# A change to a kernel

A Trainium2 kernel in Tile. Each change is traced through the code before it is run; then its result is given, and at the end why.

## The inputs

From the reference program:

~~~python
D_MODEL = 1024
BATCH = 1
SEQ = 256
DEPTH = 1
MLA_HEADS = 8
MLA_NOPE = 64
MLA_ROPE = 32
MLA_V = 64
Q_LORA = 256
KV_LORA = 128
ROPE_THETA = 10000.0
ATTN_Q_BLOCK = 128
MOBA_HEADS = 8
MOBA_HD = 64
MOBA_BLOCK = 256
MOBA_TOPK = 3
MOBA_Q_CHUNK = 16
D_FF = 2816
CONV_W = 3
MIX_W = MLA_HEADS * MLA_V + MOBA_HEADS * MOBA_HD
MOBA_W = MOBA_HEADS * MOBA_HD
IN_COLS = Q_LORA + KV_LORA + MLA_ROPE + 3 * MOBA_W
SPLITS = [Q_LORA, Q_LORA + KV_LORA, Q_LORA + KV_LORA + MLA_ROPE,
          Q_LORA + KV_LORA + MLA_ROPE + MOBA_W, Q_LORA + KV_LORA + MLA_ROPE + 2 * MOBA_W]
EPS = 1e-5
kernel_name = "hymba_mla_moba_deepnorm_convffn"
_first_inputs = setup_inputs
_narrow_inputs = setup_inputs
~~~

The reference program's inputs, by name, type and shape:

~~~text
x: float32 [1, 256, 1024]
w_in: float32 [1, 1024, 1952]
q_norm_g: float32 [1, 256]
w_uq: float32 [1, 256, 768]
kv_norm_g: float32 [1, 128]
w_ukv: float32 [1, 128, 1024]
w_o: float32 [1, 1024, 1024]
ln1_g: float32 [1, 1024]
ln1_b: float32 [1, 1024]
w_up: float32 [1, 1024, 5632]
conv_w: float32 [1, 3, 5632]
conv_b: float32 [1, 5632]
w_down: float32 [1, 2816, 1024]
ln2_g: float32 [1, 1024]
ln2_b: float32 [1, 1024]
~~~

## The kernel

This version passes the check below.

~~~python
from contextlib import ExitStack, nullcontext
import numpy as np
import concourse.bass as bass
import concourse.tile as tile
from concourse import mybir
from concourse._compat import with_exitstack
F32 = mybir.dt.float32
F32R = mybir.dt.float32r
AF = mybir.ActivationFunctionType
ALU = mybir.AluOpType
P = 128
S = 256
D = 1024
NT = S // P
KT = D // P
QL, KVL, RO, NOPE, VD, H = 256, 128, 32, 64, 64, 8
QKD = NOPE + RO
HD = 64
NC0 = QL + KVL + RO
FF = 2816
NF = FF // P
HALF = 512
EPS = 1e-5
ALPHA = 2.0 ** 0.25
NEG = -1.0e30
CH = 1024
C_CHUNKS = ((0, 1), (1, 2), (3, 2), (5, 2), (7, 1))
V_CHUNKS = ((0, 2), (2, 2), (4, 2), (6, 2))
TURN_AFTER = 4
LAG = 2
BEFORE = 2
A0, A4 = 2, 0
WARM = (6, 5)
WARM_NARROW = 3
HELD = 6
HALVES = ((0, 512), (512, 512))
COLS = ((HALVES, HALVES), (HALVES, ((0, 512), (512, 256), (768, 256))))
ATTW_BUFS = 2
FILL = (8000, 1500, 1500, 1700)
EARLY = 1
NARROW = 1
RES = 8
RAW_BUFS, HI_BUFS, LO_BUFS = 7, 7, 7
@with_exitstack
def layer_kernel(ctx: ExitStack, tc: tile.TileContext, a, out):
    nc = tc.nc
    const = ctx.enter_context(tc.tile_pool(name="const", bufs=1))
    raws = ctx.enter_context(tc.tile_pool(name="raws", bufs=RAW_BUFS))
    his = ctx.enter_context(tc.tile_pool(name="his", bufs=HI_BUFS))
    los = ctx.enter_context(tc.tile_pool(name="los", bufs=LO_BUFS))
    acts = ctx.enter_context(tc.tile_pool(name="acts", bufs=1))
    ps_acc = ctx.enter_context(tc.tile_pool(name="ps_acc", bufs=4, space=bass.MemoryType.PSUM))
    ps_wk = ctx.enter_context(tc.tile_pool(name="ps_wk", bufs=4, space=bass.MemoryType.PSUM))
    def acc_tile(name):
        return ps_acc.tile([P, HALF], F32, tag="acc", name=name)
    def wk_tile(name):
        return ps_wk.tile([P, HALF], F32, tag="wk", name=name)
    def row_tiles(name, i):
        tiles = {}
        for t in range(NT):
            for c, (o, n) in enumerate(COLS[i][t]):
                tiles[t, o] = wk_tile(f"{name}{t}{o}") if c == 2 else acc_tile(f"{name}{t}{o}")
        return tiles
    def load(src, n, name):
        raw = raws.tile([P, CH], F32, tag="raw", name="r_" + name)
        load.last = nc.sync.dma_start(raw[:, :n], src)
        return raw
    def split(raw, n, name, hi=None, lo=None, parts=1):
        if hi is None:
            hi = his.tile([P, CH], F32R, tag="hi", name="h_" + name)
            lo = los.tile([P, CH], F32R, tag="lo", name="l_" + name)
        for i in range(parts):
            c = slice(i * n // parts, (i + 1) * n // parts)
            nc.scalar.copy(hi[:, c], raw[:, c])
            nc.vector.tensor_sub(lo[:, c], raw[:, c], hi[:, c].bitcast(F32))
        return hi, lo
    def load_split(src, n, name, parts=1):
        return split(load(src, n, name), n, name, parts=parts)
    zero = const.tile([P, P], F32, name="zero")
    nc.vector.memset(zero, 0.0)
    def keep_warm(n, name, cols=P):
        warm = wk_tile(name)
        for _ in range(n):
            tc.keep_in_program_order(nc.tensor.matmul(warm[:, :cols], zero, zero[:, :cols], start=True, stop=True))
    keep_warm(WARM[0], "warm0")
    keep_warm(WARM_NARROW, "warm0n", P // 2)
    tabs = const.tile([P, 4], F32, name="tabs")
    def preload(func, i, after=None):
        with tc.issue_after(after.ins) if after else nullcontext():
            nc.scalar.activation(tabs[:, i:i + 1], zero[:, 0:1], func)
    preload(AF.Sqrt, 0)
    att = tc.tile_pool(name="att", bufs=1)
    att_pool = att.__enter__()
    w2 = tc.tile_pool(name="attw", bufs=ATTW_BUFS)
    attw = w2.__enter__()
    sm = tc.tile_pool(name="attsm", bufs=6)
    attsm = sm.__enter__()
    xraw = att_pool.tile([P, KT, S], F32, tag="m8b", name="xraw")
    x2 = acts.tile([P, KT, 2, S], F32R, tag="x", name="x2")
    xhi, xlo = x2[:, :, 0, :], x2[:, :, 1, :]
    wc = {}
    for k0, n in C_CHUNKS:
        ks = slice(k0, k0 + n)
        nc.sync.dma_start(xraw[:, ks, :], a["xT"][:, ks, :])
        wr = load(a["w_c"][:, k0 * NC0:(k0 + n) * NC0], n * NC0, f"wc{k0}")
        hi, lo = his.tile([P, CH], F32R, tag="hi", name=f"h_wc{k0}"), los.tile([P, CH], F32R, tag="lo", name=f"l_wc{k0}")
        for j in range(n):
            k, o = k0 + j, slice(j * NC0, (j + 1) * NC0)
            split(xraw[:, k, :], S, f"x{k}", xhi[:, k, :], xlo[:, k, :])
            split(wr[:, o], NC0, f"wc{k}", hi[:, o], lo[:, o])
            wc[k] = hi, lo, j * NC0
    dist = att_pool.tile([P, 3 * P], F32, name="dist")
    nc.gpsimd.iota(dist[:, 0:P], pattern=[[-1, P]], base=0, channel_multiplier=1,
                   allow_small_or_imprecise_dtypes=True)
    nc.gpsimd.iota(dist[:, P:], pattern=[[-1, 2 * P]], base=P, channel_multiplier=1,
                   allow_small_or_imprecise_dtypes=True)
    mask = att_pool.tile([P, 3 * P], F32, name="mask")
    nc.gpsimd.memset(mask, 0.0)
    for t in (mask, dist):
        fill = NEG if t is not dist else -NEG
        nc.gpsimd.affine_select(t[:, 0:P], t[:, 0:P], pattern=[[-1, P]], compare_op=ALU.is_ge,
                                fill=fill, base=0, channel_multiplier=1)
        nc.gpsimd.affine_select(t[:, P:], t[:, P:], pattern=[[-1, 2 * P]], compare_op=ALU.is_ge,
                                fill=fill, base=P, channel_multiplier=1)
    ident = const.tile([P, P], F32, name="ident")
    nc.gpsimd.memset(ident, 0.0)
    nc.gpsimd.affine_select(ident, ident, pattern=[[-1, P]], compare_op=ALU.not_equal, fill=1.0,
                            base=0, channel_multiplier=1)
    vecs = const.tile([P, 19], F32, name="vecs")
    nc.gpsimd.dma_start(vecs, a["vecs"])
    cw = const.tile([P, 2 * NF, 4], F32, name="cw")
    rt = const.tile([P, 2, NT, RO // 2], F32, name="rt")
    nc.gpsimd.dma_start(rt, a["rope"])
    qtab = const.tile([P, 2, S], F32, name="qtab")
    epsc = const.tile([P, 1], F32, name="epsc")
    nc.gpsimd.memset(epsc, EPS)
    qg, kvg = vecs[:, 0:2], vecs[:, 2:3]
    g1T, b1T = vecs[:, 3:11], vecs[:, 11:19]
    MSC = HD ** -0.5
    def alibi(h):
        tab = attw.tile([P, 3 * P], F32, tag="tab", name=f"tab{h}")
        slope = 2.0 ** (-8.0 * (h + 1) / H)
        nc.gpsimd.tensor_scalar(tab, dist, -slope / MSC, None, op0=ALU.mult)
        return tab
    pc = [acc_tile(f"pc{t}") for t in range(NT)]
    for k in range(KT):
        hi, lo, o = wc[k]
        for t in range(NT):
            tk = slice(t * P, (t + 1) * P)
            nc.tensor.matmul(pc[t][:, :NC0], xhi[:, k, tk], hi[:, o:o + NC0], start=(k == 0), stop=False)
            nc.tensor.matmul(pc[t][:, :NC0], xhi[:, k, tk], lo[:, o:o + NC0], start=False, stop=False)
            nc.tensor.matmul(pc[t][:, :NC0], xlo[:, k, tk], hi[:, o:o + NC0], start=False, stop=(k == KT - 1))
    kr = att_pool.tile([P, NT, RO], F32, name="kr")
    ccn = att_pool.tile([P, 2 * NT * (QL + KVL)], F32, tag="m8a", name="ccn")
    NCC = NT * (QL + KVL)
    cn = ccn[:, :NCC].rearrange("p (t c) -> p t c", t=NT)
    junk = att_pool.tile([P, QL + KVL], F32, name="junk")
    ss = att_pool.tile([P, NT, 2], F32, name="ss")
    for t in range(NT):
        nc.scalar.copy(kr[:, t, :], pc[t][:, QL + KVL:NC0])
        for j, (o, n) in enumerate(((0, QL), (QL, KVL))):
            nc.scalar.activation(junk[:, o:o + n], pc[t][:, o:o + n], AF.Square, accum_out=ss[:, t, j:j + 1])
            root = nc.scalar.activation(ss[:, t, j:j + 1], ss[:, t, j:j + 1], AF.Sqrt, bias=epsc, scale=1.0 / n)
            nc.vector.reciprocal(ss[:, t, j:j + 1], ss[:, t, j:j + 1])
            nc.vector.tensor_scalar(cn[:, t, o:o + n], pc[t][:, o:o + n], ss[:, t, j:j + 1], None, op0=ALU.mult)
    preload(AF.Exp, 1, after=root)
    hf = RO // 2
    k1, k2 = kr[:, :, :hf], kr[:, :, hf:]
    cos, sin = rt[:, 0], rt[:, 1]
    rtmp = att_pool.tile([P, 4, NT, hf], F32, name="rtmp")
    krr = att_pool.tile([P, NT, 1, RO], F32, name="krr")
    kr4 = att_pool.tile([P, NT, 4, RO], F32, name="kr4")
    for i, (u, v) in enumerate(((k1, cos), (k2, sin), (k1, sin), (k2, cos))):
        nc.gpsimd.tensor_tensor(rtmp[:, i], u, v, op=ALU.mult)
    nc.gpsimd.tensor_tensor(krr[:, :, 0, :hf], rtmp[:, 0], rtmp[:, 1], op=ALU.subtract)
    nc.gpsimd.tensor_tensor(krr[:, :, 0, hf:], rtmp[:, 2], rtmp[:, 3], op=ALU.add)
    nc.gpsimd.tensor_copy(kr4, krr.to_broadcast([P, NT, 4, RO]))
    v_a = att_pool.tile([P, NT, H // 2, 3, VD], F32, name="v_a")
    v_b = att_pool.tile([P, NT, H // 2, 3, VD], F32, name="v_b")
    for v in (v_a, v_b):
        nc.gpsimd.memset(v[:, :, :, 1, :], 0.0)
    NB = (QL + KVL) // P
    cT = ccn[:, NCC:].rearrange("p (b t) -> p b t", b=NB)
    chl = att_pool.tile([P, 2, NB, S], F32R, name="chl")
    chi, clo = chl[:, 0], chl[:, 1]
    def turn_latents():
        for b0 in range(0, NB, 2):
            pt = wk_tile(f"pct{b0}")
            for b in range(b0, min(b0 + 2, NB)):
                for t in range(NT):
                    o = (b - b0) * S + t * P
                    tc.keep_in_program_order(nc.tensor.transpose(pt[:, o:o + P], cn[:, t, b * P:(b + 1) * P], ident))
                g = qg[:, b:b + 1] if b < 2 else kvg
                nc.vector.tensor_scalar(cT[:, b, :], pt[:, (b - b0) * S:(b - b0 + 1) * S], g, None, op0=ALU.mult)
        nc.scalar.copy(chi, cT)
        nc.vector.tensor_sub(clo, cT, chi.bitcast(F32))
    pv = [acc_tile(f"pv{t}") for t in range(NT)]
    for k0, n in V_CHUNKS:
        hi, lo = load_split(a["w_v"][:, k0 * HALF:(k0 + n) * HALF], n * HALF, f"wv{k0}", parts=n)
        for k in range(k0, k0 + n):
            o = (k - k0) * HALF
            for t in range(NT):
                tk = slice(t * P, (t + 1) * P)
                for i, (st, mv) in enumerate(((xhi, hi), (xhi, lo), (xlo, hi))):
                    tc.keep_in_program_order(nc.tensor.matmul(pv[t], st[:, k, tk], mv[:, o:o + HALF],
                                                              start=(k == 0 and i == 0), stop=(k == KT - 1 and i == 2)))
            if k == TURN_AFTER:
                turn_latents()
    for t in range(NT):
        nc.scalar.copy(v_b[:, t, :, 0:3:2, :], pv[t].rearrange("p (h j c) -> p h j c", j=2, c=VD))
    with tc.issue_after(load.last.ins):
        nc.sync.dma_start(qtab, a["qtab"])
        nc.sync.dma_start(cw, a["cw"])
    qT = att_pool.tile([P, H, S], F32, tag="m8a", name="qT")
    kT = att_pool.tile([P, 2, H // 2, S], F32, tag="m8b", name="kT")
    uq = [load_split(a["w_uq"][k], H * P, f"wuq{k}") for k in range(2)]
    ukv = load_split(a["w_ukv"], CH, "wukv")
    def key_rows():
        pkr = wk_tile("pkr")
        for t in range(NT):
            nc.tensor.transpose(pkr[:, t * P:(t + 1) * P], kr4[:, t].rearrange("p r c -> p (r c)"), ident)
        ksb = att_pool.tile([P, 1, S], F32, name="ksb")
        nc.scalar.copy(ksb[:, 0, :], pkr[:, :S])
        for j, rows in enumerate((slice(NOPE, P), slice(0, NOPE))):
            nc.gpsimd.tensor_copy(kT[rows, j], ksb[rows].to_broadcast([NOPE, H // 2, S]))
    pinned = False
    def mm(*args, **kw):
        ins = nc.tensor.matmul(*args, **kw)
        return tc.keep_in_program_order(ins) if pinned else ins
    def gen_k(pr):
        hi, lo = ukv
        pk = acc_tile(f"pk{pr}")
        for i in range(2):
            ks = slice((pr + i) * P, (pr + i + 1) * P)
            o = pk[:, i * S:(i + 1) * S]
            mm(o, hi[:, ks], chi[:, 2, :], start=True, stop=False)
            yield S
            mm(o, lo[:, ks], chi[:, 2, :], start=False, stop=False)
            yield S
            mm(o, hi[:, ks], clo[:, 2, :], start=False, stop=True)
            yield S
        for j in range(2):
            rows = slice(j * NOPE, (j + 1) * NOPE)
            nc.scalar.copy(kT[rows, j, pr:pr + 2, :].rearrange("p h t -> p (h t)"), pk[rows, :])
    def gen_q(pr):
        pq = acc_tile(f"pq{pr}")
        for j in range(2):
            o = pq[:, j * S:(j + 1) * S]
            hs = slice((2 * pr + j) * P, (2 * pr + j + 1) * P)
            for k in range(2):
                hi, lo = uq[k]
                mm(o, hi[:, hs], chi[:, k, :], start=(k == 0), stop=False)
                yield S
                mm(o, lo[:, hs], chi[:, k, :], start=False, stop=False)
                yield S
                mm(o, hi[:, hs], clo[:, k, :], start=False, stop=(k == 1))
                yield S
        nc.vector.tensor_tensor(qT[:, 2 * pr:2 * pr + 2, :], pq.rearrange("p (h t) -> p h t", h=2), qtab, op=ALU.mult)
    def gen_va(t):
        tk = slice(t * P, (t + 1) * P)
        hi, lo = ukv
        pk = acc_tile(f"pva{t}")
        mm(pk, chi[:, 2, tk], hi[:, HALF:], start=True, stop=False)
        yield HALF
        mm(pk, chi[:, 2, tk], lo[:, HALF:], start=False, stop=False)
        yield HALF
        mm(pk, clo[:, 2, tk], hi[:, HALF:], start=False, stop=True)
        yield HALF
        nc.scalar.copy(v_a[:, t, :, 0:3:2, :], pk.rearrange("p (h j c) -> p h j c", j=2, c=VD))
    aThi = att_pool.tile([P, KT, S], F32R, name="aThi")
    aTlo = att_pool.tile([P, KT, S], F32R, name="aTlo")
    def softmax(psc, tab, scale, name):
        s = attw.tile([P, 3 * P], F32, tag="s", name="s" + name)
        st = attsm.tile([P, 8], F32, tag="st", name="st" + name)
        for j, sl in ((0, slice(0, P)), (1, slice(P, 3 * P))):
            nc.vector.tensor_tensor_reduce(s[:, sl], psc[:, sl], tab[:, sl], scale=-scale, scalar=3.0e38,
                                           op0=ALU.add, op1=ALU.min, accum_out=st[:, j:j + 1])
        for j, sl in ((0, slice(0, P)), (1, slice(P, 3 * P))):
            nc.scalar.activation(s[:, sl], s[:, sl], AF.Exp, bias=st[:, j:j + 1], scale=-1.0,
                                 accum_out=st[:, 4 + j:5 + j])
        nc.vector.reciprocal(st[:, 6:8], st[:, 4:6])
        p = attw.tile([P, 3 * P], F32, tag="p", name="p" + name)
        for j, sl in ((0, slice(0, P)), (1, slice(P, 3 * P))):
            nc.vector.tensor_scalar(p[:, sl], s[:, sl], st[:, 6 + j:7 + j], None, op0=ALU.mult)
        return p
    def finish_pair(po, i):
        nc.scalar.copy(aThi[:, i, :], po[:, :S])
        nc.vector.tensor_sub(aTlo[:, i, :], po[:, :S], aThi[:, i, :].bitcast(F32))
    qz = att_pool.tile([P, H, S], F32, name="qz")
    for j in range(2):
        nc.gpsimd.memset(qz[(1 - j) * HD:(2 - j) * HD, j::2, :], 0.0)
    kb = att_pool.tile([P, H // 2, S], F32, name="kb")
    po2 = wk_tile("po2").rearrange("p (b t) -> p b t", b=2)
    NP = H // 2
    class Head:
        def __init__(self, i):
            self.i, self.h, self.b = i, i % H, i >= H
            self.pr, self.j = self.h // 2, self.h % 2
            self.name = f"{'ab'[self.b]}{self.h}"
        def scores(self):
            pr, j = self.pr, self.j
            if self.b:
                q, k, tab, scale = qz[:, self.h, :], kb[:, pr, :], alibi(self.h), MSC
            else:
                q, k, tab, scale = qT[:, self.h, :], kT[:, j, pr, :], mask, QKD ** -0.5
            self.ps = wk_tile("sc" + self.name)
            mm(self.ps[:, 0:P], q[:, 0:P], k[:, 0:P], start=True, stop=True)
            mm(self.ps[:, P:3 * P], q[:, P:S], k, start=True, stop=True)
            self.p = softmax(self.ps, tab, scale, self.name)
        def transposes(self):
            for c in range(3):
                cs = slice(c * P, (c + 1) * P)
                tc.keep_in_program_order(nc.tensor.transpose(self.ps[:, cs], self.p[:, cs], ident))
            self.pT = attw.tile([P, 3 * P], F32, tag="pT", name="pT" + self.name)
            nc.scalar.copy(self.pT, self.ps[:, :3 * P])
        def values(self):
            v = v_b if self.b else v_a
            po = po2[:, self.pr % 2, :]
            v0, v1 = (v[:, t, self.pr, self.j:self.j + 2, :].rearrange("p j c -> p (j c)") for t in range(NT))
            mm(po[:, 0:S], v0, self.pT[:, 0:S], start=(self.j == 0), stop=False)
            mm(po[:, P:S], v1, self.pT[:, S:S + P], start=False, stop=(self.j == 1))
            if self.j == 1:
                finish_pair(po, self.pr + (NP if self.b else 0))
    def gen_qk(w, pr):
        hi, lo = load_split(a["w_qk"][w * 4 + pr], CH, f"wqk{w}{pr}")
        pp = acc_tile(f"pqk{w}{pr}")
        for k in range(KT):
            ks = slice(k * P, (k + 1) * P)
            for i, (wt, xt) in enumerate(((hi, xhi), (hi, xlo), (lo, xhi))):
                mm(pp[:, :S], wt[:, ks], xt[:, k, :], start=(k == 0 and i == 0), stop=(k == KT - 1 and i == 2))
                yield S
        if w:
            nc.scalar.copy(kb[:, pr, :], pp[:, :S])
        else:
            for j in range(2):
                rows = slice(j * HD, (j + 1) * HD)
                nc.scalar.copy(qz[rows, 2 * pr + j, :], pp[rows, :S])
    pm = {}
    wo = {}
    def gen_wo(k, t, cols=None):
        if not pm:
            pm.update(row_tiles("pm", 0))
        if k not in wo:
            wo[k] = load_split(a["w_o"][k], CH, f"wo{k}")
        hi, lo = wo[k]
        tk = slice(t * P, (t + 1) * P)
        for i, (st, mv) in enumerate(((aThi, hi), (aThi, lo), (aTlo, hi))):
            for o, n in cols or COLS[0][t]:
                mm(pm[t, o][:, :n], st[:, k, tk], mv[:, o:o + n],
                   start=(k == 0 and i == 0), stop=(k == KT - 1 and i == 2))
                yield n
    todo = [("q1", gen_q(1), 0)] + [(f"va{t}", gen_va(t), 0) for t in range(NT)] + [("k2", gen_k(2), 0)]
    todo += [(f"q{pr}", gen_q(pr), 0) for pr in (2, 3)]
    todo += [(f"qk{w}{pr}", gen_qk(w, pr), 0) for pr in range(NP) for w in range(2)][EARLY:]
    todo += [(f"wo{k}{t}", gen_wo(k, t), 2 * k + 2) for k in range(NP) for t in range(NT)]
    todo += [(f"wo{k}0", gen_wo(k, 0), 2 * k + 2) for k in range(NP, KT - 1)]
    done = set()
    over = 0
    def fill(rows=0, until=()):
        while todo and (rows > 0 or any(u not in done for u in until)):
            name, gen, after = todo[0]
            if after > over:
                return
            n = next(gen, None)
            if n is None:
                done.add(name)
                todo.pop(0)
            else:
                rows -= n
    def needs(i):
        pr = (i % H) // 2
        if i >= H:
            return [f"qk{w}{pr}" for w in range(2) if pr * 2 + w >= EARLY]
        return [f"q{pr}"] * (pr > 0) + ["k2"] * (pr > 1)
    def run(gen):
        for _ in gen:
            pass
    key_rows()
    run(gen_k(0))
    run(gen_q(0))
    for i in range(EARLY):
        run(gen_qk(i % 2, i // 2))
    pinned = True
    heads = [Head(i) for i in range(2 * H)]
    for i in range(2 * H + 2):
        if i < 2 * H:
            fill(until=needs(i))
            heads[i].scores()
            fill(FILL[0] if i == 0 else FILL[1])
        if 2 <= i:
            fill(until=["va0", "va1"])
            heads[i - 2].values()
            over = i - 1
            fill(FILL[2])
        if 1 <= i <= 2 * H:
            heads[i - 1].transposes()
            fill(FILL[3])
    fill(1 << 30)
    x_sb = att_pool.tile([P, NT, D], F32, tag="m8b", name="x_sb")
    for t in range(NT):
        nc.gpsimd.dma_start(x_sb[:, t, :], a["x"][:, t, :])
    late = [(k, 1, (grp,)) for grp in COLS[0][1] for k in range(NP, KT)]
    for k, t, cols in late[:2] + [(KT - 1, 0, None)] + late[2:]:
        run(gen_wo(k, t, cols))
    r = acts.tile([P, NT, D], F32, tag="r", name="r")
    x1 = acts.tile([P, KT, 2, S], F32R, tag="x", name="x1")
    x1hi, x1lo = x1[:, :, 0, :], x1[:, :, 1, :]
    lnst = acts.tile([P, 2, NT, 32], F32, tag="lnst", name="lnst")
    pin = tc.keep_in_program_order
    def ln_add(i, t, j, dst, res, acc):
        o, n = COLS[i][t][j]
        sl = slice(o, o + n)
        pin(nc.vector.scalar_tensor_tensor(dst[:, sl], res[:, sl], ALPHA, acc[t, o][:, :n], op0=ALU.mult, op1=ALU.add))
    def ln_part(i, t, j, src):
        w = min(n for _, n in COLS[i][t])
        o, n = COLS[i][t][j]
        for c in range(o // w, (o + n) // w):
            pin(nc.vector.bn_stats(lnst[:, i, t, c * 6:c * 6 + 6], src[:, c * w:(c + 1) * w]))
    def ln_root(i, t):
        st = lnst[:, i, t, :]
        c = D // min(n for _, n in COLS[i][t])
        pin(nc.vector.bn_aggr(st[:, 24:26], st[:, 0:c * 6].rearrange("p (c s) -> p c s", c=c)))
        pin(nc.scalar.activation(st[:, 26:27], st[:, 25:26], AF.Sqrt, bias=epsc))
    def ln_scale(i, t):
        st = lnst[:, i, t, :]
        pin(nc.vector.reciprocal(st[:, 26:27], st[:, 26:27]))
        return st[:, 24:25], st[:, 26:27], st[:, 27:28]
    def ln_shift(mu, rs, nm):
        pin(nc.vector.scalar_tensor_tensor(nm, mu, -1.0, rs, op0=ALU.mult, op1=ALU.mult))
    r0, r1 = r[:, 0, :], r[:, 1, :]
    halves = [slice(hf * HALF, (hf + 1) * HALF) for hf in range(2)]
    for hf in range(2):
        ln_add(0, 0, hf, r0, x_sb[:, 0, :], pm)
    for hf in range(2):
        ln_part(0, 0, hf, r0)
    ln_root(0, 0)
    ln_add(0, 1, 0, r1, x_sb[:, 1, :], pm)
    mu, rs, nm = ln_scale(0, 0)
    ln_shift(mu, rs, nm)
    for sl in halves:
        pin(nc.scalar.activation(r0[:, sl], r0[:, sl], AF.Identity, bias=nm, scale=rs))
    ln_part(0, 1, 0, r1)
    for j in range(1, len(COLS[0][1])):
        ln_add(0, 1, j, r1, x_sb[:, 1, :], pm)
        ln_part(0, 1, j, r1)
    class Turned:
        def __init__(self, t, k0, n, tile_fn):
            self.t, self.k0, self.n = t, k0, n
            self.ks, self.tk = slice(k0, k0 + n), slice(t * P, (t + 1) * P)
            self.ps = tile_fn(f"x1t{t}{k0}")
            self.x1T = attw.tile([P, n, P], F32, tag=f"x1T{t}", bufs=KT // n, name=f"x1T{t}{k0}")
            for i in range(n):
                c = slice((k0 + i) * P, (k0 + i + 1) * P)
                tc.keep_in_program_order(nc.tensor.transpose(self.ps[:, i * P:(i + 1) * P], r[:, t, c], ident))
        def affine(self, on_act, lo=0, hi=None):
            for i in range(self.n)[lo:hi]:
                k = self.k0 + i
                src, dst = self.ps[:, i * P:(i + 1) * P], self.x1T[:, i, :]
                if on_act:
                    pin(nc.scalar.activation(dst, src, AF.Identity, bias=b1T[:, k:k + 1], scale=g1T[:, k:k + 1]))
                else:
                    pin(nc.vector.tensor_scalar(dst, src, g1T[:, k:k + 1], b1T[:, k:k + 1],
                                                op0=ALU.mult, op1=ALU.add))
        def high(self):
            return pin(nc.scalar.copy(x1hi[:, self.ks, self.tk], self.x1T))
        def low(self, eng):
            return pin(eng.tensor_tensor(x1lo[:, self.ks, self.tk], self.x1T,
                                         x1hi[:, self.ks, self.tk].bitcast(F32), op=ALU.subtract))
    a0, a4 = Turned(0, 0, 4, wk_tile), Turned(0, 4, 4, wk_tile)
    keep_warm(WARM[1], "warm1")
    a0.affine(True, 0, A0)
    ln_root(0, 1)
    a0.affine(True, A0)
    a0.high()
    a0.low(nc.gpsimd)
    a4.affine(False, 0, A4)
    mu, rs, nm = ln_scale(0, 1)
    for sl in halves:
        pin(nc.vector.tensor_scalar(r1[:, sl], r1[:, sl], mu, rs, op0=ALU.subtract, op1=ALU.mult))
    tiles = [Turned(1, k0, 2, wk_tile if k0 < 4 else acc_tile) for k0 in range(0, KT, 2)]
    a4.affine(False, A4)
    tiles[0].affine(True)
    tiles[0].high()
    a4.high()
    a4.low(nc.gpsimd)
    for i in range(1, 4):
        tiles[i].affine(False)
        tiles[i - 1].low(nc.vector)
        last_a = tiles[i].high()
    last_v = tiles[3].low(nc.vector)
    sm.__exit__(None, None, None)
    w2.__exit__(None, None, None)
    att.__exit__(None, None, None)
    ff = ctx.enter_context(tc.tile_pool(name="ff", bufs=2))
    ff1 = ctx.enter_context(tc.tile_pool(name="ff1", bufs=1))
    lnv = ff1.tile([P, 4, D], F32, name="lnv")
    preload(AF.Silu, 3, after=last_a)
    pd = row_tiles("pd", 1)
    def late_split(raw, n, name, pin):
        if not pin:
            return split(raw, n, name)
        with tc.issue_after(last_a.ins), tc.issue_after(last_v.ins):
            return split(raw, n, name)
    def up(f, w):
        raw = load(a["w_up"][f, :, w, :], CH, f"wu{f}{w}")
        hi, lo = late_split(raw, CH, f"wu{f}{w}", pin=1 <= f <= 2 and (f, w) != (1, 0))
        ph = wk_tile(f"ph{f}{w}")
        if f < NARROW or (f, w) == (NF - 1, 1):
            for k in range(KT):
                ks = slice(k * P, (k + 1) * P)
                nc.tensor.matmul(ph[:, :S], hi[:, ks], x1hi[:, k, :], start=(k == 0), stop=False)
                nc.tensor.matmul(ph[:, :S], lo[:, ks], x1hi[:, k, :], start=False, stop=False)
            for k in range(KT):
                ks = slice(k * P, (k + 1) * P)
                nc.tensor.matmul(ph[:, :S], hi[:, ks], x1lo[:, k, :], start=False, stop=(k == KT - 1))
            h = ph[:, :S]
        else:
            for k in range(KT):
                ks = slice(k * P, (k + 1) * P)
                nc.tensor.matmul(ph, hi[:, ks], x1[:, k].rearrange("p i t -> p (i t)"), start=(k == 0), stop=False)
            for k in range(KT):
                ks = slice(k * P, (k + 1) * P)
                nc.tensor.matmul(ph[:, :S], lo[:, ks], x1hi[:, k, :], start=False, stop=(k == KT - 1))
            hb = ff.tile([P, S], F32, tag=f"hb{w}", name=f"hb{f}{w}")
            nc.scalar.copy(hb, ph[:, S:])
            h = ff.tile([P, S], F32, tag=f"h{w}", name=f"h{f}{w}")
            nc.vector.tensor_tensor(h, ph[:, :S], hb, op=ALU.add)
        c = cw[:, w * NF + f, :]
        hc = ff.tile([P, S], F32, tag=f"hc{w}", name=f"hc{f}{w}")
        nc.scalar.activation(hc, h, AF.Identity, bias=c[:, 3:4], scale=c[:, 2:3])
        for j in (1, 2):
            nc.vector.scalar_tensor_tensor(hc[:, j:S], h[:, 0:S - j], c[:, 2 - j:3 - j], hc[:, j:S],
                                           op0=ALU.mult, op1=ALU.add)
        return hc
    def gate(f):
        hg = up(f, 0)
        hu = up(f, 1)
        nc.scalar.activation(hg, hg, AF.Silu)
        gt = ff.tile([P, S], F32, tag="gt", name=f"gt{f}")
        nc.vector.tensor_tensor(gt, hg, hu, op=ALU.mult)
        ghi = ff.tile([P, S], F32R, tag="ghi", bufs=HELD + LAG, name=f"ghi{f}")
        glo = ff.tile([P, S], F32R, tag="glo", bufs=HELD + LAG, name=f"glo{f}")
        rounded = nc.scalar.copy(ghi, gt)
        if f == NF - 1:
            preload(AF.Sqrt, 2, after=rounded)
        nc.vector.tensor_sub(glo, gt, ghi.bitcast(F32))
        return ghi, glo
    in_order = False
    def down_step(f, t, g, w, cols=None):
        (ghi, glo), (hi, lo) = g, w
        tk = slice(t * P, (t + 1) * P)
        for i, (st, mv) in enumerate(((ghi, hi), (ghi, lo), (glo, hi))):
            for o, n in cols or COLS[1][t]:
                ins = nc.tensor.matmul(pd[t, o][:, :n], st[:, tk], mv[:, o:o + n],
                                 start=(f == 0 and i == 0), stop=(f == NF - 1 and i == 2))
                if in_order:
                    tc.keep_in_program_order(ins)
    held = {}
    def down(f, g):
        raw = load(a["w_down"][f], CH, f"wd{f}")
        if f < NF - HELD:
            w = late_split(raw, CH, f"wd{f}", pin=f < 2)
        else:
            w = split(raw, CH, f"wd{f}", *(ff1.tile([P, CH], F32R, name=f"{c}d{f}") for c in ("h", "l")))
        down_step(f, 0, g, w)
        if f < NF - HELD:
            down_step(f, 1, g, w)
        else:
            held[f] = (g, w)
    gates = {}
    for f in range(NF):
        gates[f] = gate(f)
        if f >= LAG:
            down(f - LAG, gates.pop(f - LAG))
        if f == 4:
            for i in range(4):
                nc.sync.dma_start(lnv[:, i, :], a["ln"][i:i + 1, :].to_broadcast([P, D]))
        if RES <= f < RES + 2 * NT:
            t, i = divmod(f - RES, 2)
            nc.vector.tensor_tensor(r[:, t, :], r[:, t, :], lnv[:, i, :], op=(ALU.mult, ALU.add)[i])
    in_order = True
    for f in range(NF - LAG, NF - 1):
        down(f, gates.pop(f))
    late = [(f, grp) for grp in COLS[1][1] for f in range(NF - HELD, NF)]
    def late_steps(n):
        for f, grp in late[:n]:
            down_step(f, 1, *held[f], cols=(grp,))
        del late[:n]
    late_steps(BEFORE)
    down(NF - 1, gates.pop(NF - 1))
    late_steps(len(late))
    def centre(y, sl, mu):
        pin(nc.vector.scalar_tensor_tensor(y[:, sl], y[:, sl], mu, lnv[:, 2, sl], op0=ALU.subtract, op1=ALU.mult))
    def scale(y, sl, rs):
        pin(nc.vector.scalar_tensor_tensor(y[:, sl], y[:, sl], rs, lnv[:, 3, sl], op0=ALU.mult, op1=ALU.add))
    def store(t, sl):
        nc.sync.dma_start(out[t * P:(t + 1) * P, sl], r[:, t, sl])
    for hf in range(2):
        ln_add(1, 0, hf, r0, r0, pd)
    for hf in range(2):
        ln_part(1, 0, hf, r0)
    ln_root(1, 0)
    ln_add(1, 1, 0, r1, r1, pd)
    mu, rs, nm = ln_scale(1, 0)
    ln_shift(mu, rs, nm)
    sl = halves[1]
    nc.scalar.activation(r0[:, sl], r0[:, sl], AF.Identity, bias=nm, scale=rs)
    nc.gpsimd.tensor_tensor(r0[:, sl], r0[:, sl], lnv[:, 2, sl], op=ALU.mult)
    nc.gpsimd.tensor_tensor(r0[:, sl], r0[:, sl], lnv[:, 3, sl], op=ALU.add)
    store(0, sl)
    centre(r0, halves[0], mu)
    ln_part(1, 1, 0, r1)
    scale(r0, halves[0], rs)
    store(0, halves[0])
    for j in range(1, len(COLS[1][1])):
        ln_add(1, 1, j, r1, r1, pd)
        ln_part(1, 1, j, r1)
    ln_root(1, 1)
    mu = lnst[:, 1, 1, 24:25]
    centre(r1, halves[0], mu)
    _, rs, _ = ln_scale(1, 1)
    scale(r1, halves[0], rs)
    store(1, halves[0])
    centre(r1, halves[1], mu)
    for sl in (slice(HALF, HALF + S), slice(HALF + S, D)):
        scale(r1, sl, rs)
        store(1, sl)
def _layout(x, w_in, q_norm_g, w_uq, kv_norm_g, w_ukv, w_o, ln1_g, ln1_b,
            w_up, conv_w, conv_b, w_down, ln2_g, ln2_b):
    c = np.ascontiguousarray
    f = lambda v: np.asarray(v, np.float32)
    x, wi = f(x)[0], f(w_in)[0]
    arr = {}
    arr["x"] = c(x.reshape(NT, P, D).transpose(1, 0, 2))
    arr["xT"] = c(x.T.reshape(KT, P, S).transpose(1, 0, 2))
    tok = lambda w: c(w.reshape(KT, P, w.shape[1]).transpose(1, 0, 2).reshape(P, -1))
    arr["w_c"] = tok(wi[:, :NC0])
    arr["w_v"] = tok(wi[:, NC0 + 2 * H * HD:])
    wqk = wi[:, NC0:NC0 + 2 * H * HD]
    arr["w_qk"] = c(wqk.reshape(KT, P, 8, P).transpose(2, 1, 0, 3).reshape(8, P, CH))
    wq = f(w_uq)[0].reshape(2, P, H, QKD)
    hr = RO // 2
    nope, rot = wq[..., :NOPE], wq[..., list(range(NOPE, QKD)) + list(range(NOPE + hr, QKD)) + list(range(NOPE, NOPE + hr))]
    even, odd = np.concatenate([nope, rot], -1), np.concatenate([rot, nope], -1)
    arr["w_uq"] = c(np.stack([even[:, :, 0::2], odd[:, :, 1::2]], 3).reshape(2, P, H * P))
    wk = f(w_ukv)[0].reshape(KVL, H, NOPE + VD)
    arr["w_ukv"] = c(np.concatenate([wk[:, :, :NOPE].reshape(KVL, -1), wk[:, :, NOPE:].reshape(KVL, -1)], 1))
    arr["w_o"] = c(f(w_o)[0].reshape(KT, P, D))
    arr["w_up"] = c(f(w_up)[0].reshape(KT, P, 2, NF, P).transpose(3, 1, 2, 0, 4).reshape(NF, P, 2, CH))
    arr["w_down"] = c(f(w_down)[0].reshape(NF, P, D))
    col = lambda v: f(v)[0].reshape(-1, P).T
    arr["vecs"] = c(np.concatenate([col(q_norm_g), col(kv_norm_g), col(ln1_g), col(ln1_b)], 1))
    arr["cw"] = c(np.concatenate([f(conv_w)[0], f(conv_b)[0][None]], 0).reshape(4, 2 * NF, P).transpose(2, 1, 0))
    arr["ln"] = c(np.stack([f(ln1_g)[0], f(ln1_b)[0], f(ln2_g)[0], f(ln2_b)[0]]))
    hf = RO // 2
    inv = (np.float32(10000.0) ** (-np.arange(hf, dtype=np.float32) / np.float32(hf))).astype(np.float32)
    ang = np.arange(S, dtype=np.float32)[:, None] * inv[None, :]
    cs = np.stack([np.cos(ang), np.sin(ang)]).astype(np.float32)
    cosT, sinT = cs[0].T, cs[1].T
    rows = np.concatenate([cosT, cosT, -sinT, sinT])
    ones = np.ones((NOPE, S), np.float32)
    arr["qtab"] = c(np.stack([np.concatenate([ones, rows]), np.concatenate([rows, ones])], 1))
    arr["rope"] = c(cs.reshape(2, NT, P, hf).transpose(2, 0, 1, 3))
    return arr
def kernel(**inputs):
    import concourse.bacc as bacc
    from concourse.bass_utils import run_bass_kernel_spmd
    arrays = _layout(**inputs)
    nc = bacc.Bacc("TRN2", target_bir_lowering=False, num_devices=1)
    args = {n: nc.dram_tensor(f"in_{n}", v.shape, F32, kind="ExternalInput").ap() for n, v in arrays.items()}
    out = nc.dram_tensor("out_0", (S, D), F32, kind="ExternalOutput").ap()
    with tile.TileContext(nc) as tc:
        layer_kernel(tc, args, out)
    r = run_bass_kernel_spmd(nc, [{f"in_{n}": v for n, v in arrays.items()}], core_ids=[0])
    return np.asarray(r.results[0]["out_0"]).reshape(1, S, D)
~~~

## The check

Each version is built for the chip and then run in the instruction-level simulator with its race detector on. The run must end, and the outputs must be finite and agree with the reference within bounds. A version can fail by a data race, a semaphore race, a deadlock, NaN or inf, wrong values, a read of memory that it has not written, or a refusal by the build. The simulator fills memory that was never written with NaN and refuses most reads of bytes that still belong to an earlier tile. Tile gives a tile its slot at its first write; tiles of one tag take their slots in the order in which the code first writes them, while other ready work may be reordered; a deadlock over slots is found when the kernel is built. The race detector takes semaphore waits and drains, with what follows from them, as order. Queue order serves between TensorE's matmuls and transposes, except in the row-tile case below; on another engine it does not order a compute instruction's write after an earlier compute instruction's read, whatever the distance. It also counts as data races, when nothing orders them, two engines on one PSUM bank and 32-partition quadrant, reads included; two matmuls from different row tiles of one tiling mode into one bank and quadrant; and two Pool instructions in which different Q7 cores both read or both write the same 16 partitions, the cores being counted from each operand's start partition. A wait on an engine's compute instruction covers its earlier compute instructions. Most reads of SBUF or PSUM bytes last written under another tensor's name are refused, padding included.

## Change 1, to the kernel above

~~~diff
--- before.py
+++ after.py
@@ -29,16 +29,16 @@
 TURN_AFTER = 4
 LAG = 2
 BEFORE = 2
+TURN = (8, 1)
 A0, A4 = 2, 0
-WARM = (6, 5)
+WARM = (6,)
 WARM_NARROW = 3
 HELD = 6
 HALVES = ((0, 512), (512, 512))
 COLS = ((HALVES, HALVES), (HALVES, ((0, 512), (512, 256), (768, 256))))
 ATTW_BUFS = 2
-FILL = (8000, 1500, 1500, 1700)
+FILL = (8000, 1250, 1250, 1400)
 EARLY = 1
-NARROW = 1
 RES = 8
 RAW_BUFS, HI_BUFS, LO_BUFS = 7, 7, 7
 @with_exitstack
@@ -352,8 +352,7 @@
     todo = [("q1", gen_q(1), 0)] + [(f"va{t}", gen_va(t), 0) for t in range(NT)] + [("k2", gen_k(2), 0)]
     todo += [(f"q{pr}", gen_q(pr), 0) for pr in (2, 3)]
     todo += [(f"qk{w}{pr}", gen_qk(w, pr), 0) for pr in range(NP) for w in range(2)][EARLY:]
-    todo += [(f"wo{k}{t}", gen_wo(k, t), 2 * k + 2) for k in range(NP) for t in range(NT)]
-    todo += [(f"wo{k}0", gen_wo(k, 0), 2 * k + 2) for k in range(NP, KT - 1)]
+    todo += [(f"wo{k}0", gen_wo(k, 0), 2 * k + 2) for k in range(KT - 1)]
     done = set()
     over = 0
     def fill(rows=0, until=()):
@@ -399,9 +398,14 @@
     x_sb = att_pool.tile([P, NT, D], F32, tag="m8b", name="x_sb")
     for t in range(NT):
         nc.gpsimd.dma_start(x_sb[:, t, :], a["x"][:, t, :])
-    late = [(k, 1, (grp,)) for grp in COLS[0][1] for k in range(NP, KT)]
-    for k, t, cols in late[:2] + [(KT - 1, 0, None)] + late[2:]:
-        run(gen_wo(k, t, cols))
+    late = [(k, 1, (grp,)) for grp in COLS[0][1] for k in range(KT)]
+    def late_rows(n):
+        for k, t, cols in late[:n]:
+            run(gen_wo(k, t, cols))
+        del late[:n]
+    late_rows(2)
+    run(gen_wo(KT - 1, 0))
+    late_rows(TURN[0])
     r = acts.tile([P, NT, D], F32, tag="r", name="r")
     x1 = acts.tile([P, KT, 2, S], F32R, tag="x", name="x1")
     x1hi, x1lo = x1[:, :, 0, :], x1[:, :, 1, :]
@@ -440,9 +444,6 @@
     for sl in halves:
         pin(nc.scalar.activation(r0[:, sl], r0[:, sl], AF.Identity, bias=nm, scale=rs))
     ln_part(0, 1, 0, r1)
-    for j in range(1, len(COLS[0][1])):
-        ln_add(0, 1, j, r1, x_sb[:, 1, :], pm)
-        ln_part(0, 1, j, r1)
     class Turned:
         def __init__(self, t, k0, n, tile_fn):
             self.t, self.k0, self.n = t, k0, n
@@ -466,28 +467,53 @@
         def low(self, eng):
             return pin(eng.tensor_tensor(x1lo[:, self.ks, self.tk], self.x1T,
                                          x1hi[:, self.ks, self.tk].bitcast(F32), op=ALU.subtract))
-    a0, a4 = Turned(0, 0, 4, wk_tile), Turned(0, 4, 4, wk_tile)
-    keep_warm(WARM[1], "warm1")
-    a0.affine(True, 0, A0)
-    ln_root(0, 1)
-    a0.affine(True, A0)
+    a0 = Turned(0, 0, 4, wk_tile)
+    late_rows(TURN[1])
+    a4 = Turned(0, 4, 4, wk_tile)
+    late_rows(len(late))
+    a0.affine(True)
     a0.high()
     a0.low(nc.gpsimd)
-    a4.affine(False, 0, A4)
+    a4.affine(False)
+    a4.high()
+    a4.low(nc.gpsimd)
+    for j in range(1, len(COLS[0][1])):
+        ln_add(0, 1, j, r1, x_sb[:, 1, :], pm)
+        ln_part(0, 1, j, r1)
+    ln_root(0, 1)
     mu, rs, nm = ln_scale(0, 1)
     for sl in halves:
         pin(nc.vector.tensor_scalar(r1[:, sl], r1[:, sl], mu, rs, op0=ALU.subtract, op1=ALU.mult))
-    tiles = [Turned(1, k0, 2, wk_tile if k0 < 4 else acc_tile) for k0 in range(0, KT, 2)]
-    a4.affine(False, A4)
+    w_first = [load_split(a["w_up"][0, :, w, :], CH, f"wu0{w}") for w in range(2)]
+    ph_first = [wk_tile(f"ph0{w}") for w in range(2)]
+    def first_high(w, t):
+        tk = slice(t * P, (t + 1) * P)
+        o = ph_first[w].rearrange("p (i t) -> p i t", i=2)
+        for k in range(KT):
+            ks = slice(k * P, (k + 1) * P)
+            pin(nc.tensor.matmul(o[:, :, tk], w_first[w][0][:, ks], x1[:, k, :, tk], start=(k == 0 and t == 0), stop=False))
+    def first_low(w, t):
+        tk = slice(t * P, (t + 1) * P)
+        for k in range(KT):
+            ks = slice(k * P, (k + 1) * P)
+            pin(nc.tensor.matmul(ph_first[w][:, tk], w_first[w][1][:, ks], x1hi[:, k, tk], start=False, stop=(k == KT - 1)))
+    first_high(0, 0)
+    first_low(0, 0)
+    first_high(1, 0)
+    tiles = [Turned(1, k0, 2, acc_tile) for k0 in (0, 2)]
+    first_low(1, 0)
+    tiles += [Turned(1, k0, 2, acc_tile) for k0 in (4, 6)]
     tiles[0].affine(True)
     tiles[0].high()
-    a4.high()
-    a4.low(nc.gpsimd)
     for i in range(1, 4):
         tiles[i].affine(False)
         tiles[i - 1].low(nc.vector)
         last_a = tiles[i].high()
     last_v = tiles[3].low(nc.vector)
+    first_high(0, 1)
+    first_low(0, 1)
+    first_high(1, 1)
+    first_low(1, 1)
     sm.__exit__(None, None, None)
     w2.__exit__(None, None, None)
     att.__exit__(None, None, None)
@@ -502,10 +528,11 @@
         with tc.issue_after(last_a.ins), tc.issue_after(last_v.ins):
             return split(raw, n, name)
     def up(f, w):
-        raw = load(a["w_up"][f, :, w, :], CH, f"wu{f}{w}")
-        hi, lo = late_split(raw, CH, f"wu{f}{w}", pin=1 <= f <= 2 and (f, w) != (1, 0))
-        ph = wk_tile(f"ph{f}{w}")
-        if f < NARROW or (f, w) == (NF - 1, 1):
+        ph = ph_first[w] if f == 0 else wk_tile(f"ph{f}{w}")
+        if f:
+            raw = load(a["w_up"][f, :, w, :], CH, f"wu{f}{w}")
+            hi, lo = late_split(raw, CH, f"wu{f}{w}", pin=1 <= f <= 2 and (f, w) != (1, 0))
+        if (f, w) == (NF - 1, 1):
             for k in range(KT):
                 ks = slice(k * P, (k + 1) * P)
                 nc.tensor.matmul(ph[:, :S], hi[:, ks], x1hi[:, k, :], start=(k == 0), stop=False)
@@ -513,14 +540,16 @@
             for k in range(KT):
                 ks = slice(k * P, (k + 1) * P)
                 nc.tensor.matmul(ph[:, :S], hi[:, ks], x1lo[:, k, :], start=False, stop=(k == KT - 1))
-            h = ph[:, :S]
-        else:
+        elif f:
             for k in range(KT):
                 ks = slice(k * P, (k + 1) * P)
                 nc.tensor.matmul(ph, hi[:, ks], x1[:, k].rearrange("p i t -> p (i t)"), start=(k == 0), stop=False)
             for k in range(KT):
                 ks = slice(k * P, (k + 1) * P)
                 nc.tensor.matmul(ph[:, :S], lo[:, ks], x1hi[:, k, :], start=False, stop=(k == KT - 1))
+        if (f, w) == (NF - 1, 1):
+            h = ph[:, :S]
+        else:
             hb = ff.tile([P, S], F32, tag=f"hb{w}", name=f"hb{f}{w}")
             nc.scalar.copy(hb, ph[:, S:])
             h = ff.tile([P, S], F32, tag=f"h{w}", name=f"h{f}{w}")
~~~

### Trace

1. The diff, hunk by hunk.
   - Constants: `TURN = (8, 1)` is new, `WARM` loses its second entry, `FILL` shrinks and `NARROW` goes. `RAW_BUFS, HI_BUFS, LO_BUFS = 7, 7, 7` stays as context.
   - `todo`: only `gen_wo(k, 0)` for `k in range(KT - 1)`. The token-half-1 steps for k = 0..3 leave the list.
   - `late`: now `for grp in COLS[0][1] for k in range(KT)`, run in parts by `late_rows`. Touches the `wo` entries (tags "hi" and "lo") and the `pm` banks.
   - The LN part for t = 1, j = 1 moves later.
   - `a0` and `a4` are interleaved with `late_rows`; `keep_warm` "warm1" goes. Touches tag "wk".
   - `w_first`, `ph_first`, `first_high`, `first_low`: up-projection f = 0, one token half at a time. Touches "raw", "hi", "lo", two "wk" banks and `x1`.
   - The `Turned(1, ...)` tiles are now all on tag "acc".
   - `up`: f = 0 uses `ph_first` and the two-column-half form.

2. Names and Python flow. `late_rows` reads `late` from the enclosing function, and `del late[:n]` deletes a slice without rebinding. The later `late = [(f, grp) ...]` rebinds only after the last call of `late_rows`. `WARM[1]` and `NARROW` have no remaining use. In `up` with f = 0, `hi` and `lo` are unset, but both branches that use them are skipped: `elif f` is false and `(0, w)` is not `(NF - 1, 1)`. Tracing runs through.

3. PSUM bits in `first_high`. Is an element accumulated onto stale data? For w = 0, t = 0 the k = 0 matmul has start=True and writes columns 0..127 and 256..383 of the bank. By the Trainium skill's PSUM page, that clears the bits of the whole 2 KiB bank on the written quadrants (all four, since M is 128) and sets those of the written columns. `first_low(0, 0)` adds on columns 0..127, whose bits are set. At t = 1 the k = 0 matmul has start=False and writes 128..255 and 384..511, whose bits are clear, so it overwrites; k = 1..7 add. `first_high(1, 0)` works in another tile, hence another bank, and clears nothing of w = 0. The early `stop` does not change bits. The operand shapes agree: `o[:, :, tk]` and `x1[:, k, :, tk]` are both [128, 2, 128], 256 columns. By the bits alone, the sums are right.

4. Does `up(0, w)` read written columns? `hb` copies `ph[:, S:]`, that is 256..511, written by both `first_high` halves. `h` adds `ph[:, :S]`, also fully written. This closes.

5. "acc" and "wk" slots. `row_tiles("pm", 0)` gives four "acc" tiles, two halves for each of two token halves. They are first written in the order (0,0), (0,512), (1,0), (1,512). The earlier `pp` tiles come from `todo` entries drained before the first `wo` entry. The four `Turned(1, ...)` tiles need the four `pm` banks, whose last readers are the `ln_add` calls now placed before them. On "wk", `a0`, `a4`, `ph00` and `ph01` are four tiles for four slots, all earlier ones being dead by then. These counts fit.

6. "hi" and "lo" slots under the new `wo` use. `gen_wo` has `if k not in wo: wo[k] = load_split(a["w_o"][k], CH, f"wo{k}")`, and each such call takes one "hi" and one "lo" tile. Question: how many `wo` tiles live at once against 7 slots?
   - Before the change, `wo0`..`wo3` had both token halves inside `todo`, so only `wo4`..`wo7` waited for `late`: four live tiles.
   - After it, every `wo[k]` has readers in `late`, once per column group. `COLS[0][1]` is `HALVES`, so there are two groups.

7. By hand. The main loop ends with `over` = 16, and the largest `after` among the `wo` entries is 2·6 + 2 = 14, so `fill(1 << 30)` empties `todo`. `wo0`..`wo6` are then loaded, split and used for t = 0: seven "hi" and seven "lo" tiles.
   - `late_rows(2)`: (0, group 0), (1, group 0).
   - `run(gen_wo(KT - 1, 0))`: k = 7 is not in `wo`, so `load_split` wants an eighth "hi" and an eighth "lo" tile.
   - `late_rows(8)`: (2..7, group 0), (0, group 1), (1, group 1).
   - `late_rows(1)`: (2, group 1), after `a0`.
   - `late_rows(len(late))`: (3..7, group 1), after `a4`.

   The last reader of `wo0` is (0, 1, group 1), traced after the matmuls of `wo7`. The last readers of `wo1`..`wo6` come later still. When `wo7` is first written by `nc.scalar.copy(hi[:, c], raw[:, c])`, all seven earlier tiles have readers ahead.

8. Could the scheduler free one of them first? It would have to run (0, 1, group 1) before the `wo7` matmuls. `pinned = True` was set before the head loop, so `mm` returns `tc.keep_in_program_order(ins)` for every matmul of `gen_wo`. The three products of (0, 1, group 1) are held behind `gen_wo(7, 0)`, whose matmuls read `wo7`'s `hi` and `lo`. A slot returns to its pool only after all accessors of the tile holding it. So the `wo7` split waits for a slot of `wo0`..`wo6`, the release of `wo0` waits for (0, 1, group 1), that waits in program order for the `wo7` matmuls, and those wait for the split.

9. Could another tile's slot serve? The "hi" tag has 7 slots in all. The older holders (`wc`, `wv`, `wuq`, `wukv`, `wqk`) come earlier in tag order, so at best all 7 slots are free for `wo0`..`wo6`. The eighth has nothing left to take. `wu00` and `wu01` come later in tag order. The cycle holds on every schedule, and the "lo" tag has the same one.

10. Remaining places, briefly. `w_first` is loaded after all `late` readers, so it adds no further cycle. `x1` takes the single-buffer slot of `x2`, whose readers in `gen_qk` are traced long before. The halves of `r1` are written by both `ln_add` calls before the statistics read them.

11. Weighing. The PSUM bits, the bank counts and the new reads close. The fault found is slot demand: eight `wo` tiles must be live on tags of seven buffers, with the eighth's use pinned ahead of the first's last use. It depends on no timing and is met while the kernel is being built, before any race or value could be observed. The forecast is a deadlock over slots.

Verdict before the run: it deadlocks (chance of passing: 3 in 100).

### Result

The version deadlocked.

~~~text
DeadlockException: Deadlock detected!
Tile h_wo7_1205 (needed by I-1207, InstTensorCopy from kernel.py::74) is waiting for a slot of tag 'hi' of pool 'his' (bufs=7); all of that tag's slots are held by h_wo0_1046, h_wo1_1067, h_wo2_1096, h_wo3_1128, h_wo4_1149, h_wo5_1168, h_wo6_1184.
Tile r_wd0_1590 (needed by I-1591, InstDMACopy from kernel.py::66) is waiting for a slot of tag 'raw' of pool 'raws' (bufs=7); all of that tag's slots are held by r_wo7_1203, r_wu00_1303, r_wu01_1309, r_wu10_1453, r_wu11_1484, r_wu20_1522, r_wu21_1553.
If the tiles on a line above must be live at the same time, raise bufs= for their tag or give some of them another tag.
  line 701, in kernel: with tile.TileContext(nc) as tc:
~~~

## Why change 1 failed

Another version passed the same check. Against the failing version:

~~~diff
--- before.py
+++ after.py
@@ -29,6 +29,7 @@
 TURN_AFTER = 4
 LAG = 2
 BEFORE = 2
+KEPT = 1
 TURN = (8, 1)
 A0, A4 = 2, 0
 WARM = (6,)
@@ -352,7 +353,8 @@
     todo = [("q1", gen_q(1), 0)] + [(f"va{t}", gen_va(t), 0) for t in range(NT)] + [("k2", gen_k(2), 0)]
     todo += [(f"q{pr}", gen_q(pr), 0) for pr in (2, 3)]
     todo += [(f"qk{w}{pr}", gen_qk(w, pr), 0) for pr in range(NP) for w in range(2)][EARLY:]
-    todo += [(f"wo{k}0", gen_wo(k, 0), 2 * k + 2) for k in range(KT - 1)]
+    todo += [(f"wo{k}{t}", gen_wo(k, t), 2 * k + 2) for k in range(KEPT) for t in range(NT)]
+    todo += [(f"wo{k}0", gen_wo(k, 0), 2 * k + 2) for k in range(KEPT, KT - 1)]
     done = set()
     over = 0
     def fill(rows=0, until=()):
@@ -398,7 +400,8 @@
     x_sb = att_pool.tile([P, NT, D], F32, tag="m8b", name="x_sb")
     for t in range(NT):
         nc.gpsimd.dma_start(x_sb[:, t, :], a["x"][:, t, :])
-    late = [(k, 1, (grp,)) for grp in COLS[0][1] for k in range(KT)]
+    late = [(k, 1, (grp,)) for k in range(KEPT, NP) for grp in COLS[0][1]]
+    late += [(k, 1, (grp,)) for grp in COLS[0][1] for k in range(NP, KT)]
     def late_rows(n):
         for k, t, cols in late[:n]:
             run(gen_wo(k, t, cols))
@@ -476,7 +479,7 @@
     a0.low(nc.gpsimd)
     a4.affine(False)
     a4.high()
-    a4.low(nc.gpsimd)
+    a4.low(nc.vector)
     for j in range(1, len(COLS[0][1])):
         ln_add(0, 1, j, r1, x_sb[:, 1, :], pm)
         ln_part(0, 1, j, r1)
@@ -491,7 +494,7 @@
         o = ph_first[w].rearrange("p (i t) -> p i t", i=2)
         for k in range(KT):
             ks = slice(k * P, (k + 1) * P)
-            pin(nc.tensor.matmul(o[:, :, tk], w_first[w][0][:, ks], x1[:, k, :, tk], start=(k == 0 and t == 0), stop=False))
+            pin(nc.tensor.matmul(o[:, :, tk], w_first[w][0][:, ks], x1[:, k, :, tk], start=(k == 0), stop=False))
     def first_low(w, t):
         tk = slice(t * P, (t + 1) * P)
         for k in range(KT):
~~~

The message reports a slot cycle on tag `hi`. `HI_BUFS` is 7. The change queues `gen_wo(k, 0)` for `range(KT - 1)`, so `wo0` to `wo6` take seven slots, and it leaves token half 1 to `late = [(k, 1, (grp,)) for grp in COLS[0][1] for k in range(KT)]`. `late_rows(2)` runs group 0 of k = 0 and 1, then `run(gen_wo(KT - 1, 0))` asks for `h_wo7`. Each of the seven still has a group-1 reader traced later, and `pinned = True` makes `mm` keep those matmuls in program order behind those of `wo7`. The copy into `h_wo7` waits for a release that waits for its own readers. The rule, that a slot is held until a tile's last accessor, comes from the message's list of holders and the code's counts. The `raw` line follows likely: `r_wo7` cannot be consumed, and the later loads fill the other six slots.

The repair cures it. `KEPT = 1` puts both halves of `wo0` back into `todo`, and `late` opens with both groups of k = 1, so `wo0` and `wo1` have their last readers traced before `wo7`. That leaves `wo2` to `wo7`, six tiles for seven slots. The old kernel finished k = 0 to 3 in `todo`, leaving four.

On a chip. The build stops while the instructions are being ordered, so no program exists and nothing reaches a chip.

The trace in hindsight. No step that the forecast rests on is false. One clause of step 5 is inexact: with `EARLY = 1` the first `pp` tile, `pqk00`, comes from `run(gen_qk(i % 2, i // 2))` before the head loop and not from `todo`, which still puts it ahead of the first `wo` entry. Steps 6 to 8 decided it: seven `wo` tiles held, an eighth wanted, and its matmuls pinned ahead of every last reader. The message names exactly those seven holders and `h_wo7`. Step 9's claim that "the "lo" tag has the same one" follows from `LO_BUFS` of 7, but the message names only `hi`, so no run shows it. The blocked `raw` wait was not forecast and is likely a consequence. Step 3's accumulation without a second `start` was never reached by this build; the result leaves it not run. No step rested on left-out lines.

To carry over. When a change defers the last use of tiles kept in a dictionary, count how many of one tag still have a reader pinned after the next tile's first use, and compare that with its `bufs`.
